# A change to a kernel

A Trainium2 kernel in Tile for eight cores. Each change is traced through the code before it is run; then its result is given, and at the end why.

## The inputs

From the reference program:

~~~python
D_MODEL = 1024
BATCH = 1
SEQ = 512
DEPTH = 2
CHUNK = 64
Q_BLOCK = 128
P_DIM = 256
MLA_HEADS = 8
MLA_NOPE = 64
MLA_ROPE = 32
MLA_V = 64
Q_LORA = 256
KV_LORA = 256
ROPE_BASE = 10000.0
SB_HEADS = 8
SB_DIM = 64
FOX_HEADS = 16
FOX_DIM = 64
D_FF = ((-(-8 * D_MODEL // 3)) + 255) // 256 * 256
DEEPNORM_ALPHA = (2.0 * DEPTH) ** 0.25
DEEPNORM_BETA = (8.0 * DEPTH) ** -0.25
N_EVEN = (DEPTH + 1) // 2
N_ODD = DEPTH // 2
IN_A = Q_LORA + KV_LORA + MLA_ROPE
IN_B = 3 * SB_HEADS * SB_DIM
IN_C = 3 * FOX_HEADS * FOX_DIM + FOX_HEADS
MIX_A = MLA_HEADS * MLA_V + SB_HEADS * SB_DIM
MIX_C = FOX_HEADS * FOX_DIM
kernel_name = "hybrid_mla_stickbreak_fox_deepnorm"
_drawn_inputs = setup_float32
def setup_float32(seed: int = 0) -> dict:
    key = jax.random.key(0)
    ks = iter(jax.random.split(key, 32))
    def dense(shape, fan_in, scale=1.0):
        return jax.random.normal(next(ks), shape, jnp.float32) * (fan_in ** -0.5) * scale
    def gain(shape):
        return 1.0 + 0.02 * jax.random.normal(next(ks), shape, jnp.float32)
    def bias(shape):
        return 0.02 * jax.random.normal(next(ks), shape, jnp.float32)
    return {
        "x": jax.random.normal(next(ks), (BATCH, SEQ, D_MODEL), jnp.float32),
        "p": jax.random.normal(next(ks), (DEPTH, BATCH, SEQ, P_DIM), jnp.float32),
        "a_w_in": dense((N_EVEN, D_MODEL, IN_A + IN_B), D_MODEL),
        "a_q_norm": gain((N_EVEN, Q_LORA)),
        "a_w_uq": dense((N_EVEN, Q_LORA, MLA_HEADS * (MLA_NOPE + MLA_ROPE)), Q_LORA),
        "a_kv_norm": gain((N_EVEN, KV_LORA)),
        "a_w_ukv": dense((N_EVEN, KV_LORA, MLA_HEADS * (MLA_NOPE + MLA_V)), KV_LORA),
        "a_w_out": dense((N_EVEN, MIX_A, D_MODEL), MIX_A, DEEPNORM_BETA),
        "c_w_in": dense((N_ODD, D_MODEL, IN_C), D_MODEL),
        "c_b_f": jax.random.uniform(next(ks), (N_ODD, FOX_HEADS), jnp.float32, 1.0, 4.0),
        "c_w_out": dense((N_ODD, MIX_C, D_MODEL), MIX_C, DEEPNORM_BETA),
        "ffn_w1": dense((DEPTH, D_MODEL, D_FF), D_MODEL),
        "ffn_w3": dense((DEPTH, D_MODEL, D_FF), D_MODEL),
        "ffn_w2": dense((DEPTH, D_FF, D_MODEL), D_FF, DEEPNORM_BETA),
        "ln1_g": gain((DEPTH, D_MODEL)),
        "ln1_b": bias((DEPTH, D_MODEL)),
        "ln2_g": gain((DEPTH, D_MODEL)),
        "ln2_b": bias((DEPTH, D_MODEL)),
        "ple_w_proj": dense((DEPTH, P_DIM, D_MODEL), P_DIM),
        "ple_w_gate": dense((DEPTH, D_MODEL, D_MODEL), D_MODEL),
        "ple_b_gate": bias((DEPTH, D_MODEL)),
    }
def setup_float32(seed=0):
    import zlib
    import numpy as np
    out = dict(_drawn_inputs(seed))
    spreads = {}
    factors = {'a_q_norm': 8.0, 'a_kv_norm': 8.0, 'ple_b_gate': 8.0}
    for name, (base, spread) in spreads.items():
        noise = np.random.default_rng([zlib.crc32(name.encode()), seed]).standard_normal(out[name].shape)
        drawn = base * np.exp(spread * noise) if base else spread * noise
        out[name] = __import__('jax').numpy.asarray(drawn.astype(out[name].dtype))
    for name, factor in factors.items():
        out[name] = (out[name] * factor).astype(out[name].dtype)
    return out
def setup_inputs():
    return {k: jnp.asarray(v).astype(jnp.bfloat16) for k, v in setup_float32(0).items()}
~~~

## The kernel

This version passes the check below.

~~~python
import numpy as np
from concourse import mybir
import concourse.bass as bass
from concourse.kernels.custom_comms.mesh import tile_mesh_allgather_device, tile_mesh_alltoall_device
BF = mybir.dt.bfloat16
F32 = mybir.dt.float32
FP = mybir.dt.float16
AF = mybir.ActivationFunctionType
ALU = mybir.AluOpType
AX = mybir.AxisListType
SYNC = mybir.DependencyInfo(mybir.DependencyClass.Sync, mybir.DependencyReason.DATA)
RG = [list(range(8))]
ALL = ("core_a", "core_b", "hbm")
ALPHA = float(4.0 ** 0.25)
NEG = -1.0e30
def input_shard_spec():
    return {
        "a_w_uq": (None, None, ALL),
        "a_w_ukv": (None, None, ALL),
        "ffn_w1": (None, None, ALL),
        "ffn_w3": (None, None, ALL),
        "ffn_w2": (None, ALL, None),
    }
def _tables():
    i = np.arange(128)
    p, f = i[:, None], i[None, :]
    t = {}
    t["ident"] = (p == f).astype(np.float32)
    t["negtri"] = -(p >= f).astype(np.float32)
    t["negones"] = -np.ones((128, 128), np.float32)
    t["m_mla"] = np.where(f // 64 <= p // 64, 0.0, NEG).astype(np.float32)
    t["m_cau"] = np.where(f <= p, 0.0, NEG).astype(np.float32)
    t["m_sbT"] = np.where(p < f, 0.0, NEG).astype(np.float32)
    t["m_01"] = (p < f).astype(np.float32)
    e4 = np.zeros((128, 128), np.float32)
    for g in range(4):
        e4[g, g * 32:(g + 1) * 32] = 1.0
    t["e4"] = e4
    for h in range(2):
        s = np.zeros((128, 128), np.float32)
        s[h, :] = 1.0
        s[2 + h, :] = 1.0
        t["sel%d" % h] = s
    import ml_dtypes
    hi = float(np.float32(ALPHA).astype(ml_dtypes.bfloat16))
    t["ah"] = t["ident"] * hi
    t["al"] = t["ident"] * (ALPHA - hi)
    t["tri"] = (p <= f).astype(np.float32)
    t["gm"] = (p % 32 == f % 32).astype(np.float32) * 0.25
    msc = np.zeros((128, 128), np.float32)
    msc[2:4, 0] = -1.0
    msc[:, 1] = -0.5
    t["misc"] = msc
    bfc = np.concatenate([t[k] for k in BNAMES], axis=1)
    inv = 1.0 / (10000.0 ** (np.arange(0, 32, 2, dtype=np.float32) / 32))
    ang = np.arange(512, dtype=np.float32)[:, None] * inv[None, :].astype(np.float32)
    c, s = np.cos(ang), np.sin(ang)
    krt = np.concatenate([c, c, -s, s], axis=1).astype(np.float32)
    qrt = np.concatenate([c, c, s, s], axis=1).T
    return bfc, krt, np.ascontiguousarray(qrt).astype(np.float32)
BNAMES = ["ident", "negtri", "negones", "m_mla", "m_cau", "m_sbT", "m_01", "e4", "sel0", "sel1", "ah", "al", "tri", "gm", "misc"]
class PEW:
    def __init__(self, eng):
        self.eng, self.t = eng, 0.0
    def _cost(self, o, rhs, mul):
        n = 1
        for d in o.shape[1:]:
            n *= d
        c = max(n / 2400.0, 0.027) + 0.002
        if rhs.dtype == F32:
            c *= 4
        self.t += c * mul
    def matmul(self, o, l, r, **kw):
        m = o.shape[0]
        self._cost(o, r, m / 128.0 if m in (32, 64) else 1.0)
        return self.eng.matmul(o, l, r, **kw)
    def transpose(self, o, i, ident):
        self._cost(o, i, 1.0)
        return self.eng.transpose(o, i, ident)
class Proc:
    def __init__(self, gen, ready=0.0, parent=None, rank=0):
        self.gen, self.ready, self.parent, self.kids, self.rank = gen, ready, parent, 0, rank
def run_procs(pe, procs, idle):
    live = list(procs)
    while live:
        p = min(live, key=lambda q: (max(q.ready, pe.t), q.ready, q.rank))
        if p.ready > pe.t:
            idle(p.ready - pe.t)
            pe.t = max(pe.t, p.ready)
        try:
            y = next(p.gen)
        except StopIteration:
            live.remove(p)
            if p.parent is not None:
                p.parent.kids -= 1
                p.parent.ready = max(p.parent.ready, pe.t)
                if p.parent.kids == 0:
                    live.append(p.parent)
            continue
        if isinstance(y, list):
            live.remove(p)
            p.kids, p.ready = len(y), pe.t
            live.extend(Proc(g, pe.t, p, p.rank + j * 0.01) for j, g in enumerate(y))
        elif isinstance(y, tuple):
            p.ready = max(pe.t, y[1])
        else:
            p.ready = pe.t + y
def kernel(tc, ins, outs):
    nc = tc.nc
    out = outs[0]
    pe, act, dve, pool = PEW(nc.tensor), nc.scalar, nc.vector, nc.gpsimd
    bfc, krt, qrt = _tables()
    import ml_dtypes
    d_id = nc.inline_tensor(np.ascontiguousarray(bfc[:, 0:128]).astype(ml_dtypes.bfloat16), name="c_id")
    d_bfc = nc.inline_tensor(np.ascontiguousarray(bfc[:, 128:]).astype(ml_dtypes.bfloat16), name="c_bf")
    d_krt = nc.inline_tensor(krt, name="c_krt")
    d_qrt = nc.inline_tensor(qrt, name="c_qrt")
    pid = nc.partition_id()
    with tc.sbuf_pool(name="sb", bufs=1) as sb, tc.psum_pool(name="ps", bufs=1) as ps:
        def T(shape, dt, name, tag=None, bufs=1):
            return sb.tile(shape, dt, name=name, tag=tag or name, bufs=bufs)
        EV = {}
        def PT(name, tag="S", shape=(128, 512), dt=F32):
            return ps.tile(list(shape), dt, name=name, tag=tag, bufs={"S": 3, "T": 2, "A": 2, "D": 1}[tag])
        def after(d, ev):
            if ev is not None:
                tc.add_manual_dep(d.ins, ev.ins.name, SYNC, reason="paced load")
        def ld(o, i, ev=None):
            d = nc.sync.dma_start(out=o, in_=i)
            after(d, ev)
            return d
        ci = T([128, 128], BF, "ci")
        cb = T([128, 128 * (len(BNAMES) - 1)], BF, "cb")
        C = {n: cb[:, (i - 1) * 128:i * 128] for i, n in enumerate(BNAMES)}
        C["ident"] = ci[:]
        idh = T([128, 128], FP, "idh")
        krs = T([64, 64], F32, "krs")
        qrs = T([128, 512], F32, "qrs")
        x_own = T([64, 1024], BF, "x_own")
        xin = ins["x"][0]
        act.dma_start(out=ci[:], in_=d_id[:, :])
        for h in range(2):
            ld(x_own[h * 32:(h + 1) * 32, :], xin[bass.ds(pid * 32 + h * 256, 32), :])
        wc = T([128, 8, 544], BF, "wc")
        wcv = ins["a_w_in"][0][:, 0:544].rearrange("(k p) n -> p k n", p=128)
        ld(wc[:, 0:4, :], wcv[:, 0:4, :])
        for h in range(2):
            act.dma_start(out=krs[h * 32:(h + 1) * 32, :], in_=d_krt[bass.ds(pid * 32 + h * 256, 32), :])
        ld(wc[:, 4:8, :], wcv[:, 4:8, :])
        xoT = T([128, 8, 64], BF, "xoT")
        xsend = T([128, 2, 8, 32], BF, "xsend")
        xall0 = [T([128, 8, 8, 32], BF, "xin%d" % h, tag="xall%d" % h) for h in range(2)]
        wout, gate, proj, w1, w3, w2 = {}, {}, {}, {}, {}, {}
        vec4 = T([4, 5, 2, 256], BF, "vec4")
        p_own = T([128, 256], BF, "p_own")
        wfx = T([128, 8, 386], BF, "wfx")
        bfb = T([1, 130], BF, "bfb")
        onesrow = T([1, 128], BF, "onesrow")
        nhalf = T([128, 1], F32, "nhalf")
        nmask = T([128, 1], F32, "nmask")
        tri = T([128, 128], F32, "tri")
        ones32 = T([128, 128], F32, "ones32")
        gmat = T([128, 128], F32, "gmat")
        aid = T([128, 128], F32, "aid")
        pool.memset(nhalf[:], -0.5)
        eps = T([1, 1], F32, "eps")
        pool.memset(eps[:], 1e-5)
        pool.memset(bfb[:, 0:128], 0.0)
        pool.memset(onesrow[:], 1.0)
        pool.memset(ones32[:], 1.0)
        def p_wout(l):
            wout[l] = t = T([128, 8, 1024], BF, "wout%d" % l, tag="wout")
            if l == 0:
                v = ins["a_w_out"][0].rearrange("(j r p) n -> j p r n", j=2, p=64)
                return [(t[j * 64:(j + 1) * 64, q * 4:q * 4 + 4, :], v[j][:, q * 4:q * 4 + 4, :]) for q in range(2) for j in range(2)]
            v = ins["c_w_out"][0].rearrange("(k p) n -> p k n", p=128)
            return [(t[:, q:q + 2, :], v[:, q:q + 2, :]) for q in range(0, 8, 2)]
        def p_big(dst, key, name, src, tag, nk=8, step=2):
            dst[key] = t = T([128, nk, 1024], BF, name, tag=tag)
            v = src.rearrange("(k p) n -> p k n", p=128)
            return [(t[:, q:q + step, :], v[:, q:q + step, :]) for q in range(0, nk, step)]
        def p_w13(l):
            r = []
            for d, n in ((w1, "w1"), (w3, "w3")):
                d[l] = t = T([128, 8, 352], BF, "%s_%d" % (n, l), tag=n)
                v = ins["ffn_" + n][l].rearrange("(k p) n -> p k n", p=128)
                r += [(t[:, q * 4:q * 4 + 4, :], v[:, q * 4:q * 4 + 4, :]) for q in range(2)]
            return r
        def p_w2(l):
            w2[l] = c = T([128, 3, 1024], BF, "w2_%d" % l, tag="w2")
            return [(c[:, 0:2, :], ins["ffn_w2"][l][0:256, :].rearrange("(k p) n -> p k n", p=128)),
                    (c[0:96, 2, :], ins["ffn_w2"][l][256:352, :])]
        def p_vec():
            return [(vec4[:, j, :, :], ins[n].rearrange("l (g f) -> g l f", g=4))
                    for j, n in enumerate(["ln1_g", "ln1_b", "ln2_g", "ln2_b", "ple_b_gate"])]
        def p_own_rows():
            return [(p_own[(l * 2 + h) * 32:(l * 2 + h + 1) * 32, :], ins["p"][l, 0, bass.ds(pid * 32 + h * 256, 32), :])
                    for l in range(2) for h in range(2)]
        def p_wfx():
            cw = ins["c_w_in"][0]
            r = [(wfx[:, :, j * 128:(j + 1) * 128], cw[:, bass.ds(pid * 128 + 1024 * j, 128)].rearrange("(k p) n -> p k n", p=128)) for j in range(3)]
            r.append((wfx[:, :, 384:386], cw[:, bass.ds(pid * 2 + 3072, 2)].rearrange("(k p) n -> p k n", p=128)))
            r.append((bfb[:, 128:130], ins["c_b_f"][0:1, bass.ds(pid * 2, 2)]))
            return r
        def fetch(ev, *lists):
            for l in lists:
                for o, i in l:
                    ld(o, i, ev)
        pool.tensor_copy(idh[:], C["ident"])
        pool.tensor_scalar(out=aid[:], in0=C["ident"], scalar1=ALPHA, scalar2=None, op0=ALU.mult)
        uqs = T([128, 2, 128], FP, "uqs")
        ukvs = T([128, 2, 128], FP, "ukvs")
        gqf = T([128, 2, 2], F32, "gqf")
        def prep_small():
            dve.tensor_copy(gqf[:], gq[:])
            for f in range(2):
                dve.tensor_scalar(out=uqs[:, f, 0:96], in0=uq[:, f, :], scalar1=gqf[:, 0, f:f + 1], scalar2=float(96.0 ** -0.5), op0=ALU.mult, op1=ALU.mult)
                dve.tensor_scalar(out=uqs[:, f, 96:112], in0=uqs[:, f, 80:96], scalar1=-1.0, scalar2=None, op0=ALU.mult)
                dve.tensor_copy(uqs[:, f, 112:128], uqs[:, f, 64:80])
                dve.tensor_scalar(out=ukvs[:, f, :], in0=ukv[:, f, :], scalar1=gqf[:, 1, f:f + 1], scalar2=None, op0=ALU.mult)
            dve.tensor_copy(tri[:], C["tri"])
            dve.tensor_copy(gmat[:], C["gm"])
            dve.tensor_copy(nmask[:], C["misc"][:, 0:1])
        EXG = {}
        cTa = T([128, 8, 320], FP, "cTa")
        wsb = T([128, 8, 3, 64], BF, "wsb")
        uq = T([128, 2, 96], BF, "uq")
        ukv = T([128, 2, 128], BF, "ukv")
        gq = T([128, 2, 2], BF, "gq")
        def proc_c():
            yield ("at", 13.0)
            tp = PT("tp_xo", "T", (128, 1024), BF)
            for k in range(8):
                pe.transpose(tp[:, k * 64:(k + 1) * 64], x_own[:, k * 128:(k + 1) * 128], C["ident"][0:64, 0:64])
            EV["xs"] = dve.tensor_copy(xsend[:].rearrange("p h k t -> p k h t"), tp[:, 0:512].rearrange("p (k h t) -> p k h t", k=8, h=2))
            dve.tensor_copy(xoT[:].rearrange("p k t -> p (k t)"), tp[:, 0:512])
            for h in range(2):
                tile_mesh_allgather_device(tc, xall0[h][:].rearrange("p r k t -> p r (k t)"), xsend[:, h].rearrange("p k t -> p (k t)"),
                                           "R p f -> S p R f", replica_groups=RG, stream="AB"[h])
            for j in range(3):
                ld(wsb[:, :, j, :], ins["a_w_in"][0][:, bass.ds(pid * 64 + 544 + 512 * j, 64)].rearrange("(k p) n -> p k n", p=128), EV["xs"])
            ld(cb[:], d_bfc[:, :], EV["xs"])
            ld(gq[:, 0, :], ins["a_q_norm"][0].rearrange("(f p) -> p f", p=128), EV["xs"])
            ld(gq[:, 1, :], ins["a_kv_norm"][0].rearrange("(f p) -> p f", p=128), EV["xs"])
            ld(uq[:], ins["a_w_uq"][0].rearrange("(f p) n -> p f n", p=128), EV["xs"])
            ld(ukv[:], ins["a_w_ukv"][0].rearrange("(f p) n -> p f n", p=128), EV["xs"])
            yield ("at", 15.0)
            cps = PT("cps", "A")
            kps_ = PT("krps", "A")
            for q in range(2):
                for k in range(q * 4, q * 4 + 4):
                    st, sp_ = (k == 0), (k == 7)
                    pe.matmul(cps[0:64, 0:256], xoT[:, k, :], wc[:, k, 0:256], start=st, stop=sp_, skip_group_check=True)
                    pe.matmul(cps[64:128, 0:256], xoT[:, k, :], wc[:, k, 256:512], start=st, stop=sp_, skip_group_check=True)
                for k in range(q * 4, q * 4 + 4):
                    pe.matmul(kps_[0:64, 0:32], xoT[:, k, :], wc[:, k, 512:544], start=(k == 0), stop=(k == 7))
                if q == 0:
                    yield ("at", 16.6)
            junk = T([128, 256], BF, "junk", bufs=2)
            ss = T([128, 1], F32, "ss")
            act.activation(junk[:], cps[:, 0:256], AF.Square, scale=1.0 / 16, accum_out=ss[:])
            msq = T([128, 1], F32, "msq")
            dve.tensor_scalar(out=msq[:], in0=ss[:], scalar1=1e-6, scalar2=None, op0=ALU.add)
            rr = T([128, 1], F32, "rr")
            pool.tensor_tensor(out=rr[:], in0=msq[:], in1=nhalf[:], op=ALU.pow)
            krt_ = T([64, 128], FP, "krtile")
            pool.memset(krt_[:, 0:64], 0.0)
            ka = T([64, 32], F32, "ka")
            kb_ = T([64, 32], F32, "kb_")
            dve.tensor_tensor(out=ka[:], in0=kps_[0:64, 0:32], in1=krs[:, 0:32], op=ALU.mult)
            dve.tensor_tensor(out=kb_[:, 0:16], in0=kps_[0:64, 16:32], in1=krs[:, 32:48], op=ALU.mult)
            dve.tensor_tensor(out=kb_[:, 16:32], in0=kps_[0:64, 0:16], in1=krs[:, 48:64], op=ALU.mult)
            dve.tensor_tensor(out=krt_[:, 64:96], in0=ka[:], in1=kb_[:], op=ALU.add)
            dve.tensor_tensor(out=krt_[:, 96:128], in0=ka[:], in1=kb_[:], op=ALU.add)
            cn = T([128, 256], FP, "cn")
            dve.tensor_scalar(out=cn[:], in0=cps[:, 0:256], scalar1=rr[:, 0:1], scalar2=None, op0=ALU.mult)
            yield 2.5
            tp = PT("tp_c", "T", (128, 1024), FP)
            for f in range(2):
                pe.transpose(tp[:, f * 128:(f + 1) * 128], cn[:, f * 128:(f + 1) * 128], idh[:])
            pe.transpose(tp[:, 256:320], krt_[:], idh[0:64, 0:64])
            cT = T([128, 320], FP, "cT")
            ev_c = dve.tensor_copy(cT[:], tp[:, 0:320])
            tile_mesh_allgather_device(tc, cTa[:], cT[:], "R p f -> S p R f", replica_groups=RG, stream="C")
            EXG["c"] = pe.t + 4.8
            prep_small()
            fetch(ev_c, [(qrs[64:128, :], d_qrt[:, :])], p_wout(0), p_vec(), p_w13(0))
            yield ("at", 30.0)
            prep_vectors()
        qTs, kTs = T([64, 512], BF, "qTs"), T([64, 512], BF, "kTs")
        vs = T([128, 4, 64], BF, "vs")
        qTm, kTm = T([128, 512], FP, "qTm"), T([128, 512], FP, "kTm")
        vm = T([128, 4, 64], FP, "vm")
        qTf, kTf = T([128, 512], BF, "qTf"), T([128, 512], BF, "kTf")
        vf = T([128, 4, 128], BF, "vf")
        sp4 = T([128, 4, 4], F32, "sp4")
        spc = T([128, 3, 4], F32, "spc")
        a4 = T([4, 512], BF, "a4")
        sbsp = {}
        infl = []
        vb = T([128, 5, 2, 256], F32, "vb")
        def prep_vectors():
            for j in range(4):
                t = PT("vps%d" % j, "A")
                pe.matmul(t[:], C["e4"][0:4, :], vec4[:, j].rearrange("p l f -> p (l f)"), start=True, stop=True)
                (act.copy if j % 2 else dve.tensor_copy)(vb[:, j].rearrange("p l f -> p (l f)"), t[:])
        pT = T([128, 2, 128], BF, "pT")
        phalf = {}
        def prep_p():
            yield ("at", 56.0)
            tp = PT("tp_p", "T", (128, 1024), BF)
            for f in range(2):
                pe.transpose(tp[:, f * 128:(f + 1) * 128], p_own[:, f * 128:(f + 1) * 128], C["ident"])
            dve.tensor_copy(pT[:].rearrange("p f t -> p (f t)"), tp[:, 0:256])
            for l in range(2):
                for h in range(2):
                    t = PT("pp%d%d" % (l, h), "A")
                    i = l * 2 + h
                    for f in range(2):
                        for g in range(4):
                            pe.matmul(t[g * 32:(g + 1) * 32, 0:256], pT[:, f, i * 32:(i + 1) * 32], proj[l][:, f, g * 256:(g + 1) * 256],
                                      start=(f == 0), stop=(f == 1), tile_position=(0, g * 32), skip_group_check=True)
                    d = T([128, 256], F32, "ph%d%d" % (l, h))
                    act.activation(d[:], t[:, 0:256], AF.Copy, scale=0.5)
                    phalf[l, h] = d
        def sb_qkv(h):
            hs = slice(h * 256, (h + 1) * 256)
            xa = xall0[h]
            yield ("at", 20.5 if h == 0 else 22.0)
            qk = PT("sbqk", "S")
            for k in range(8):
                pe.matmul(qk[:, 0:256].rearrange("p (r t) -> p r t", r=8), wsb[:, k, 0:2, :].rearrange("p j n -> p (j n)"), xa[:, :, k, :], start=(k == 0), stop=(k == 7))
            act.activation(qTs[:, hs], qk[0:64, 0:256], AF.Copy, scale=0.125)
            dve.tensor_copy(kTs[:, hs], qk[64:128, 0:256])
            yield 0
            v = PT("sbv", "S")
            for b in range(2):
                for k in range(8):
                    for r in range(4):
                        pe.matmul(v[r * 32:(r + 1) * 32, b * 64:(b + 1) * 64], xa[:, b * 4 + r, k, :], wsb[:, k, 2, :],
                                  start=(k == 0 and b == 0), stop=(k == 7), tile_position=(0, r * 32), skip_group_check=True)
            dve.tensor_copy(vs[:, h * 2:h * 2 + 2, :].rearrange("p b n -> p (b n)"), v[:, 0:128])
        def sb_softplus(h):
            yield 0.5
            Z = {}
            nkb = h * 2 + 2
            for pr in range(nkb // 2):
                z = PT("sbz%d" % pr, "SSA"[h + pr])
                for j in range(2):
                    kb = pr * 2 + j
                    c0 = 128 if kb == h * 2 + 1 else 0
                    Z[kb] = (z, j * 256, c0)
                    pe.matmul(z[:, j * 256 + c0:(j + 1) * 256], kTs[:, kb * 128:(kb + 1) * 128], qTs[:, h * 256 + c0:(h + 1) * 256],
                              start=(j == 0), stop=False, skip_group_check=True)
            sp = T([128, nkb, 256], BF, "sbsp%d" % h)
            for kb in range(nkb):
                z, o, c0 = Z[kb]
                act.activation(sp[:, kb, c0:256], z[:, o + c0:o + 256], AF.Softplus)
                if kb >= h * 2:
                    dve.tensor_tensor(out=sp[:, kb, c0:c0 + 128], in0=sp[:, kb, c0:c0 + 128], in1=C["m_01"], op=ALU.mult)
            sbsp[h] = (sp, Z, nkb)
            yield (2.8 if h == 0 else 2.0)
        def sb_exp(h):
            sp, Z, nkb = sbsp[h]
            A = T([128, nkb, 256], BF, "sba%d" % h)
            for kb in range(nkb - 1, -1, -1):
                z, o, c0 = Z[kb]
                if kb >= h * 2:
                    pe.matmul(z[:, o + c0:o + c0 + 128], C["ident"], C["m_sbT"], start=False, stop=False, skip_group_check=True)
                for k2 in range(nkb - 1, kb, -1):
                    c2 = Z[k2][2]
                    pe.matmul(z[:, o + c2:o + 256], C["negones"], sp[:, k2, c2:256], start=False, stop=False, skip_group_check=True)
                pe.matmul(z[:, o + c0:o + 256], C["negtri"], sp[:, kb, c0:256], start=False, stop=True, skip_group_check=True)
            for z, o, n in ([(Z[0][0], 0, 2)] if h == 0 else [(Z[2][0], 2, 2), (Z[0][0], 0, 2)]):
                if o == h * 2:
                    act.activation(A[:, o, :], z[:, 0:256], AF.Exp)
                    act.activation(A[:, o + 1, 128:256], z[:, 384:512], AF.Exp)
                else:
                    act.activation(A[:, o:o + 2, :].rearrange("p k t -> p (k t)"), z[:, 0:512], AF.Exp)
            sbsp[h] = (A, Z, nkb)
            yield 0
        def sb_pv(h, O):
            A, Z, nkb = sbsp[h]
            for kb in range(nkb):
                c0 = Z[kb][2]
                pe.matmul(O[64:128, c0:256], vs[:, kb, :], A[:, kb, c0:256], start=(kb == 0), stop=(kb == nkb - 1), skip_group_check=True)
        def mla_qkv(h):
            hs = slice(h * 256, (h + 1) * 256)
            def cr(f, j):
                o = f * 128 + j * 64 + h * 32
                return cTa[:, :, o:o + 32]
            yield ("at", EXG["c"])
            qp = PT("mq", "S")
            for f in range(2):
                pe.matmul(qp[:, 0:256].rearrange("p (r t) -> p r t", r=8), uqs[:, f, :], cr(f, 0), start=(f == 0), stop=(f == 1))
            act.copy(qTm[0:64, hs], qp[0:64, 0:256])
            dve.tensor_tensor(out=qTm[64:128, hs], in0=qp[64:128, 0:256], in1=qrs[64:128, hs], op=ALU.mult)
            kp = PT("mk", "S")
            for f in range(2):
                pe.matmul(kp[0:64, 0:256].rearrange("p (r t) -> p r t", r=8), ukvs[:, f, 0:64], cr(f, 1), start=(f == 0), stop=(f == 1))
            act.copy(kTm[0:64, hs], kp[0:64, 0:256])
            pool.tensor_copy(kTm[64:128, hs].rearrange("p (r t) -> p r t", r=8), cTa[64:128, :, 256 + h * 32:256 + h * 32 + 32])
            for b in range(2):
                for f in range(2):
                    o = f * 128 + 64 + h * 32
                    for r in range(4):
                        pe.matmul(kp[r * 32:(r + 1) * 32, 256 + b * 64:256 + (b + 1) * 64], cTa[:, b * 4 + r, o:o + 32], ukvs[:, f, 64:128],
                                  start=(f == 0), stop=(f == 1), tile_position=(0, r * 32), skip_group_check=True)
            dve.tensor_copy(vm[:, h * 2:h * 2 + 2, :].rearrange("p b n -> p (b n)"), kp[:, 256:384])
        def softmax_block(h, b, q_ap, k_ap, mask, aug, v_of, O, o0, nm):
            Q = h * 2 + b
            n = (Q + 1) * 128
            yield 0
            while len(infl) >= 3:
                yield 0.2
            infl.append(1)
            S = PT("S" + nm, "S")
            pe.matmul(S[:, 0:n], q_ap, k_ap(n), start=True, stop=False, skip_group_check=True)
            if aug is not None:
                pe.matmul(S[:, 0:n], aug, a4[:, 0:n], start=False, stop=False, skip_group_check=True)
            pe.matmul(S[:, n - 128:n], C["ident"], mask, start=False, stop=True, skip_group_check=True)
            st = T([128, 4], F32, "st", bufs=6)
            dve.reduce_max(st[:, 1:2], S[:, 0:n], axis=AX.X, negate=True)
            dt_, id_ = (FP, idh[:]) if nm == "m" else (BF, C["ident"])
            P = T([128, 512], dt_, "P", bufs=4)
            act.activation(P[:, 0:n], S[:, 0:n], AF.Exp, bias=st[:, 1:2], accum_out=st[:, 2:3])
            dve.reciprocal(st[:, 3:4], st[:, 2:3])
            dve.tensor_scalar(out=P[:, 0:n], in0=P[:, 0:n], scalar1=st[:, 3:4], scalar2=None, op0=ALU.mult)
            yield 1.3 + n / 512.0 * 1.3
            infl.pop()
            tp = PT("tp_P", "T", (128, 1024), dt_)
            for kb in range(Q + 1):
                pe.transpose(tp[:, kb * 128:(kb + 1) * 128], P[:, kb * 128:(kb + 1) * 128], id_)
            Pt = T([128, 512], dt_, "Pt", bufs=4)
            if b == 0:
                dve.tensor_copy(Pt[:, 0:n], tp[:, 0:n])
            else:
                act.copy(Pt[:, 0:n], tp[:, 0:n])
            yield 0.3 + n / 512.0 * 0.3
            for kb in range(Q + 1):
                pe.matmul(O[o0:o0 + 64, b * 128:(b + 1) * 128], v_of(kb), Pt[:, kb * 128:(kb + 1) * 128],
                          start=(kb == 0), stop=(kb == Q), skip_group_check=True)
        xw = {}
        def exch_o(h, l, O):
            s = T([128, 256], BF, "osend%d" % h)
            EV["o", h, l] = dve.tensor_copy(s[:], O[:, 0:256])
            r = T([128, 8, 32], BF, "orecv%d_%d" % (h, l))
            tile_mesh_alltoall_device(tc, r[:], s[:].rearrange("p (s t) -> p s t", s=8), replica_groups=RG, stream="AB"[h])
            return r
        def layer_norm(Y, l, which, h):
            st6 = T([128, 6], F32, "st6", bufs=2)
            dve.bn_stats(st6[:], Y[:, 0:256])
            st2 = T([128, 2], F32, "st2", bufs=2)
            dve.bn_aggr(st2[:], st6[:])
            dve.scalar_tensor_tensor(out=st2[:, 1:2], in0=st2[:, 0:1], scalar=st2[:, 0:1], in1=st2[:, 1:2], op0=ALU.mult, op1=ALU.add)
            yield 1.1
            pe.matmul(Y[:, 256:258], gmat[:], st2[:], start=False, stop=True, skip_group_check=True)
            ms = T([128, 4], F32, "ms", bufs=2)
            dve.tensor_copy(ms[:, 0:2], Y[:, 256:258])
            dve.scalar_tensor_tensor(out=ms[:, 2:3], in0=ms[:, 0:1], scalar=ms[:, 0:1], in1=ms[:, 1:2], op0=ALU.mult, op1=ALU.subtract, reverse1=True)
            rs = T([128, 1], F32, "rs", bufs=2)
            pool.tensor_tensor(out=rs[:], in0=ms[:, 2:3], in1=nhalf[:], op=ALU.pow)
            t = T([128, 256], F32, "lnt", bufs=2)
            dve.scalar_tensor_tensor(out=t[:], in0=Y[:, 0:256], scalar=ms[:, 0:1], in1=vb[:, which * 2, l, :], op0=ALU.subtract, op1=ALU.mult)
            xb = T([128, 256], BF, "xb", bufs=2)
            dve.scalar_tensor_tensor(out=xb[:], in0=t[:], scalar=rs[:, 0:1], in1=vb[:, which * 2 + 1, l, :], op0=ALU.mult, op1=ALU.add)
            yield 1.9
            def full():
                x = T([128, 256], F32, "xres%d" % h, bufs=2)
                dve.scalar_tensor_tensor(out=x[:], in0=t[:], scalar=rs[:, 0:1], in1=vb[:, which * 2 + 1, l, :], op0=ALU.mult, op1=ALU.add)
                return x
            return xb, full
        def to_featmajor(xb, h, nm):
            tp = PT("tp_" + nm, "T", (128, 1024), BF)
            for c in range(2):
                pe.transpose(tp[:, c * 128:(c + 1) * 128], xb[:, c * 128:(c + 1) * 128], C["ident"])
            s = T([128, 2, 4, 32], BF, "fm%d" % h, bufs=2)
            EV["x", h] = dve.tensor_copy(s[:].rearrange("p c g t -> p (c g t)"), tp[:, 0:256])
            return s
        def gather_fm(s, h):
            r = T([128, 8, 2, 4, 32], BF, "xall%d" % h, bufs=1)
            tile_mesh_allgather_device(tc, r[:].rearrange("p r c g t -> p r (c g t)"), s[:].rearrange("p c g t -> p (c g t)"),
                                       "R p f -> S p R f", replica_groups=RG, stream="AB"[h])
            return r
        def out_proj(h, l, r, xres):
            Y = PT("Y", "A")
            if l == 0:
                for j, n in enumerate(("ah", "al")):
                    for g in range(4):
                        pe.matmul(Y[g * 32:(g + 1) * 32, 0:256], C[n][0:64, h * 32:(h + 1) * 32], x_own[:, g * 256:(g + 1) * 256],
                                  start=(j == 0), stop=False, tile_position=(0, g * 32), skip_group_check=True)
            else:
                pe.matmul(Y[:, 0:256], aid[:], xres[:], start=True, stop=False, skip_group_check=True)
            pe.matmul(Y[:, 257:258], ones32[0:1, :], eps[:], start=False, stop=False, skip_group_check=True)
            for k in range(8):
                for g in range(4):
                    pe.matmul(Y[g * 32:(g + 1) * 32, 0:256], r[:, k, :], wout[l][:, k, g * 256:(g + 1) * 256],
                              start=False, stop=(k == 7), tile_position=(0, g * 32), skip_group_check=True)
            return Y
        def ffn(h, l, xa):
            u = T([128, 3, 256], BF, "u%d" % h)
            for m in range(3):
                M = 128 if m < 2 else 96
                yield 0
                ab = PT("ab", "S")
                for j, w in enumerate((w1[l], w3[l])):
                    for kc in range(8):
                        g, c = kc // 2, kc % 2
                        pe.matmul(ab[0:M, j * 256:(j + 1) * 256].rearrange("p (r t) -> p r t", r=8), w[:, kc, m * 128:m * 128 + M], xa[:, :, c, g, :],
                                  start=(kc == 0), stop=(kc == 7), skip_group_check=True)
                th = T([128, 256], F32, "th", bufs=2)
                act.activation(th[0:M, :], ab[0:M, 0:256], AF.Tanh, scale=0.5)
                v = T([128, 256], F32, "vv", bufs=2)
                dve.scalar_tensor_tensor(out=v[0:M, :], in0=th[0:M, :], scalar=1.0, in1=ab[0:M, 0:256], op0=ALU.add, op1=ALU.mult)
                dve.scalar_tensor_tensor(out=u[0:M, m, :], in0=v[0:M, :], scalar=0.5, in1=ab[0:M, 256:512], op0=ALU.mult, op1=ALU.mult)
            s = T([128, 8, 8, 32], BF, "fsend%d" % h)
            for bp in range(4):
                yield (0.6 if bp == 0 else 0)
                f2 = PT("f2", "S")
                for m in range(3):
                    M = 128 if m < 2 else 96
                    for j in range(2):
                        blk = bp * 2 + j
                        pe.matmul(f2[:, j * 256:(j + 1) * 256], w2[l][0:M, m, blk * 128:(blk + 1) * 128], u[0:M, m, :],
                                  start=(m == 0 and j == 0), stop=(m == 2), skip_group_check=True)
                o = s[:, :, bp * 2:bp * 2 + 2, :].rearrange("p s b t -> p b s t")
                i = f2[:].rearrange("p (b s t) -> p b s t", b=2, s=8)
                if bp % 2 == 0:
                    act.copy(o, i)
                else:
                    EV["f", h] = dve.tensor_copy(o, i)
            r = T([128, 8, 8, 32], BF, "frecv%d" % h)
            tile_mesh_alltoall_device(tc, r[:].rearrange("p r b t -> p r (b t)"), s[:].rearrange("p s b t -> p s (b t)"), replica_groups=RG, stream="AB"[h])
            return r
        def ffn_sum(h, r, xres):
            Y = PT("Y2", "A")
            pe.matmul(Y[:, 0:256], aid[:], xres[:], start=True, stop=False, skip_group_check=True)
            pe.matmul(Y[:, 257:258], ones32[0:1, :], eps[:], start=False, stop=False, skip_group_check=True)
            for R in range(8):
                for c in range(2):
                    for g in range(4):
                        pe.matmul(Y[g * 32:(g + 1) * 32, c * 128:(c + 1) * 128], r[:, R, g * 2 + c, :], C["ident"],
                                  start=False, stop=(R == 7), tile_position=(0, g * 32), skip_group_check=True)
            return Y
        def ple(h, l, x2, fm):
            Gp = PT("G", "A")
            pe.matmul(Gp[:, 0:256], C["e4"][0:4, :], vec4[:, 4, l, :], start=True, stop=False, skip_group_check=True)
            for kc in range(8):
                g_, c = kc // 2, kc % 2
                for g in range(4):
                    pe.matmul(Gp[g * 32:(g + 1) * 32, 0:256], fm[:, c, g_, :], gate[l][:, kc, g * 256:(g + 1) * 256],
                              start=False, stop=(kc == 7), tile_position=(0, g * 32), skip_group_check=True)
            th = T([128, 256], F32, "gth", bufs=2)
            act.activation(th[:], Gp[:, 0:256], AF.Tanh, scale=0.5)
            dve.scalar_tensor_tensor(out=th[:], in0=th[:], scalar=1.0, in1=phalf[l, h][:], op0=ALU.add, op1=ALU.mult)
            xb = T([128, 256], BF, "xb", bufs=2)
            dve.tensor_tensor(out=xb[:], in0=th[:], in1=x2[:], op=ALU.add)
            yield 1.4
            def full():
                x3 = T([128, 256], F32, "xres%d" % h, bufs=2)
                dve.tensor_tensor(out=x3[:], in0=th[:], in1=x2[:], op=ALU.add)
                return x3
            return xb, full
        def fox_qkv(h, xa):
            hs = slice(h * 256, (h + 1) * 256)
            def rh(kc):
                return xa[:, :, kc % 2, kc // 2, :]
            qk = PT("fqk", "S")
            for j in range(2):
                for kc in range(8):
                    pe.matmul(qk[:, j * 256:(j + 1) * 256].rearrange("p (r t) -> p r t", r=8), wfx[:, kc, j * 128:(j + 1) * 128], rh(kc), start=(kc == 0), stop=(kc == 7), skip_group_check=True)
            act.activation(qTf[:, hs], qk[:, 0:256], AF.Copy, scale=0.125)
            dve.tensor_copy(kTf[:, hs], qk[:, 256:512])
            yield 0
            v = PT("fv", "S")
            for b in range(2):
                pe.matmul(v[:, b * 130:b * 130 + 130], onesrow[:], bfb[:], start=True, stop=False, skip_group_check=True)
                for kc in range(8):
                    for r in range(4):
                        pe.matmul(v[r * 32:(r + 1) * 32, b * 130:b * 130 + 130], xa[:, b * 4 + r, kc % 2, kc // 2, :], wfx[:, kc, 256:386],
                                  start=False, stop=(kc == 7), tile_position=(0, r * 32), skip_group_check=True)
            vv = v[:, 0:260].rearrange("p (b n) -> p b n", b=2)
            for d in range(2):
                act.activation(sp4[:, h * 2:h * 2 + 2, d * 2:d * 2 + 2], vv[:, :, 128:130], AF.Softplus, scale=-1.0)
            dve.tensor_copy(vf[:, h * 2:h * 2 + 2, :], vv[:, :, 0:128])
            for b in range(2):
                Q = h * 2 + b
                if Q == 0:
                    dve.tensor_copy(spc[:, 0, :], sp4[:, 0, :])
                elif Q < 3:
                    dve.tensor_tensor(out=spc[:, Q, :], in0=spc[:, Q - 1, :], in1=sp4[:, Q, :], op=ALU.add)
            yield 0.9
            c4 = PT("c4", "A")
            for b in range(2):
                Q = h * 2 + b
                if Q:
                    pe.matmul(c4[0:4, b * 128:(b + 1) * 128], spc[:, Q - 1, :], ones32[:], start=(b == 0), stop=False, skip_group_check=True)
                pe.matmul(c4[0:4, b * 128:(b + 1) * 128], sp4[:, Q, :], tri[:], start=(Q == 0), stop=True, skip_group_check=True)
            hi = T([4, 256], BF, "hi4", bufs=2)
            dve.tensor_copy(hi[:], c4[0:4, 0:256])
            dve.scalar_tensor_tensor(out=a4[:, hs], in0=hi[:], scalar=nmask[0:4, :], in1=c4[0:4, 0:256], op0=ALU.mult, op1=ALU.add)
        def fox_block_gens(h, O):
            r = []
            for b in range(2):
                for hd in range(2):
                    Q = h * 2 + b
                    r.append(softmax_block(h, b, qTf[hd * 64:(hd + 1) * 64, Q * 128:(Q + 1) * 128], lambda n, hd=hd: kTf[hd * 64:(hd + 1) * 64, 0:n],
                                           C["m_cau"], C["sel%d" % hd][0:4, :], lambda kb, hd=hd: vf[:, kb, hd * 64:(hd + 1) * 64], O, hd * 64, "f"))
            return r
        def half_prog(h):
            yield from sb_qkv(h)
            yield from sb_softplus(h)
            yield from sb_exp(h)
            yield from mla_qkv(h)
            O = PT("O", "A")
            yield 0.8
            yield [softmax_block(h, b, qTm[:, (h * 2 + b) * 128:(h * 2 + b + 1) * 128], lambda n: kTm[:, 0:n], C["m_mla"], None,
                                 lambda kb: vm[:, kb, :], O, 0, "m") for b in range(2)]
            sb_pv(h, O)
            r = exch_o(h, 0, O)
            loads("o0", h)
            yield 3.6
            xres = None
            for l in range(2):
                Y = out_proj(h, l, r, xres)
                xb, full = yield from layer_norm(Y, l, 0, h)
                xa = gather_fm(to_featmajor(xb, h, "x1"), h)
                x1 = full()
                loads("x1_%d" % l, h)
                yield 4.8
                fr = yield from ffn(h, l, xa)
                loads("f%d" % l, h)
                yield 4.8
                Y = ffn_sum(h, fr, x1)
                xb, full = yield from layer_norm(Y, l, 1, h)
                fm = to_featmajor(xb, h, "x2")
                x2 = full()
                yield 0.5
                xb, full = yield from ple(h, l, x2, fm)
                if l == 0:
                    xa = gather_fm(to_featmajor(xb, h, "x3"), h)
                    xres = full()
                    loads("x3", h)
                    yield 4.8
                    yield from fox_qkv(h, xa)
                    O = PT("O", "A")
                    yield 0.9
                    yield fox_block_gens(h, O)
                    r = exch_o(h, 1, O)
                    loads("o1", h)
                    yield 3.6
            fin = T([128, 8, 256], BF, "xall%d" % h, bufs=1)
            tile_mesh_allgather_device(tc, fin[:], xb[:], "R p f -> S p R f", replica_groups=RG, stream="AB"[h])
            for g in range(4):
                (nc.sync if g % 2 else act).dma_start(out=out[0, h * 256:(h + 1) * 256, g * 256:(g + 1) * 256].rearrange("(r t) f -> t r f", r=8), in_=fin[g * 32:(g + 1) * 32])
        pend = {}
        def loads(stage, h):
            key = (stage, h)
            if key == ("o0", 0):
                g = pend["gate0"] = p_big(gate, 0, "gate0", ins["ple_w_gate"][0], "gate")
                fetch(EV["o", 0, 0], p_w2(0), g[:2])
            elif key == ("o0", 1):
                fetch(EV["o", 1, 0], pend["gate0"][2:], p_big(proj, 0, "proj0", ins["ple_w_proj"][0], "proj0", nk=2))
            elif key == ("x1_0", 0):
                fetch(EV["x", 0], p_own_rows(), p_big(proj, 1, "proj1", ins["ple_w_proj"][1], "proj1", nk=2), p_wfx())
            elif key == ("x1_0", 1):
                w = pend["wout1"] = p_wout(1)
                fetch(EV["x", 1], w[:2])
            elif key == ("f0", 0):
                fetch(EV["f", 0], pend["wout1"][2:])
            elif key == ("f0", 1):
                w = pend["w13"] = p_w13(1)
                fetch(EV["f", 1], w[:2])
            elif key == ("x3", 0):
                fetch(EV["x", 0], pend["w13"][2:])
            elif key == ("x3", 1):
                fetch(EV["x", 1], p_w2(1))
                pend["gate1"] = p_big(gate, 1, "gate1", ins["ple_w_gate"][1], "gate")
            elif key == ("o1", 0):
                fetch(EV["o", 0, 1], pend["gate1"][:2])
            elif key == ("o1", 1):
                fetch(EV["o", 1, 1], pend["gate1"][2:])
        dum = T([128, 512], BF, "dum")
        pool.memset(dum[:], 0.0)
        dps = PT("dps", "D")
        def idle(t):
            for _ in range(int((t - 0.3) * 0.7 / 0.215)):
                pe.eng.matmul(dps[0:32, :], dum[:, 0:32], dum[:], start=True, stop=True, skip_group_check=True)
        pe.t = 12.0
        with tc.manual_schedule(engines={mybir.EngineType.PE}):
            run_procs(pe, [Proc(proc_c(), 0), Proc(half_prog(0), 0, None, 1), Proc(half_prog(1), 0, None, 2), Proc(prep_p(), 0, None, 3)], idle)
~~~

## The check

Each version is built for the chip and then run in the instruction-level simulator with its race detector on. The run must end, and the outputs must be finite and agree with the reference within bounds. A version can fail by a data race, a semaphore race, a deadlock, NaN or inf, wrong values, a read of memory that it has not written, or a refusal by the build. The simulator fills memory that was never written with NaN and refuses most reads of bytes that still belong to an earlier tile. Tile gives a tile its slot at its first write; tiles of one tag take their slots in the order in which the code first writes them, while other ready work may be reordered; a deadlock over slots is found when the kernel is built.

## Change 1, to the kernel above

~~~diff
--- before.py
+++ after.py
@@ -63,6 +63,7 @@
     def __init__(self, eng):
         self.eng, self.t = eng, 0.0
     def _cost(self, o, rhs, mul):
+        mul *= 1.5
         n = 1
         for d in o.shape[1:]:
             n *= d
@@ -121,7 +122,7 @@
             return sb.tile(shape, dt, name=name, tag=tag or name, bufs=bufs)
         EV = {}
         def PT(name, tag="S", shape=(128, 512), dt=F32):
-            return ps.tile(list(shape), dt, name=name, tag=tag, bufs={"S": 3, "T": 2, "A": 2, "D": 1}[tag])
+            return ps.tile(list(shape), dt, name=name, tag=tag, bufs={"S": 4, "T": 2, "A": 2}[tag])
         def after(d, ev):
             if ev is not None:
                 tc.add_manual_dep(d.ins, ev.ins.name, SYNC, reason="paced load")
@@ -284,9 +285,9 @@
             tile_mesh_allgather_device(tc, cTa[:], cT[:], "R p f -> S p R f", replica_groups=RG, stream="C")
             EXG["c"] = pe.t + 4.8
             prep_small()
-            fetch(ev_c, [(qrs[64:128, :], d_qrt[:, :])], p_wout(0), p_vec(), p_w13(0))
-            yield ("at", 30.0)
-            prep_vectors()
+            fetch(ev_c, [(qrs[64:128, :], d_qrt[:, :])], p_vec(), p_wout(0), p_w13(0))
+            yield ("at", 27.0)
+            yield from prep_vectors()
         qTs, kTs = T([64, 512], BF, "qTs"), T([64, 512], BF, "kTs")
         vs = T([128, 4, 64], BF, "vs")
         qTm, kTm = T([128, 512], FP, "qTm"), T([128, 512], FP, "kTm")
@@ -301,6 +302,7 @@
         vb = T([128, 5, 2, 256], F32, "vb")
         def prep_vectors():
             for j in range(4):
+                yield 1.5
                 t = PT("vps%d" % j, "A")
                 pe.matmul(t[:], C["e4"][0:4, :], vec4[:, j].rearrange("p l f -> p (l f)"), start=True, stop=True)
                 (act.copy if j % 2 else dve.tensor_copy)(vb[:, j].rearrange("p l f -> p (l f)"), t[:])
@@ -345,7 +347,7 @@
             Z = {}
             nkb = h * 2 + 2
             for pr in range(nkb // 2):
-                z = PT("sbz%d" % pr, "SSA"[h + pr])
+                z = PT("sbz%d" % pr, "S")
                 for j in range(2):
                     kb = pr * 2 + j
                     c0 = 128 if kb == h * 2 + 1 else 0
@@ -389,7 +391,9 @@
             def cr(f, j):
                 o = f * 128 + j * 64 + h * 32
                 return cTa[:, :, o:o + 32]
-            yield ("at", EXG["c"])
+            while "c" not in EXG:
+                yield 0.5
+            yield ("at", EXG["c"] + 3.0 * h)
             qp = PT("mq", "S")
             for f in range(2):
                 pe.matmul(qp[:, 0:256].rearrange("p (r t) -> p r t", r=8), uqs[:, f, :], cr(f, 0), start=(f == 0), stop=(f == 1))
@@ -609,13 +613,20 @@
             return r
         def half_prog(h):
             yield from sb_qkv(h)
-            yield from sb_softplus(h)
-            yield from sb_exp(h)
-            yield from mla_qkv(h)
-            O = PT("O", "A")
-            yield 0.8
-            yield [softmax_block(h, b, qTm[:, (h * 2 + b) * 128:(h * 2 + b + 1) * 128], lambda n: kTm[:, 0:n], C["m_mla"], None,
-                                 lambda kb: vm[:, kb, :], O, 0, "m") for b in range(2)]
+            def sb_all():
+                if h:
+                    yield ("at", 31.0)
+                yield from sb_softplus(h)
+                yield from sb_exp(h)
+            def mla_all(box):
+                yield from mla_qkv(h)
+                box.append(PT("O", "A"))
+                yield 0.9
+                yield [softmax_block(h, b, qTm[:, (h * 2 + b) * 128:(h * 2 + b + 1) * 128], lambda n: kTm[:, 0:n], C["m_mla"], None,
+                                     lambda kb: vm[:, kb, :], box[0], 0, "m") for b in range(2)]
+            box = []
+            yield [sb_all(), mla_all(box)]
+            O = box[0]
             sb_pv(h, O)
             r = exch_o(h, 0, O)
             loads("o0", h)
@@ -682,10 +693,12 @@
                 fetch(EV["o", 1, 1], pend["gate1"][2:])
         dum = T([128, 512], BF, "dum")
         pool.memset(dum[:], 0.0)
-        dps = PT("dps", "D")
         def idle(t):
-            for _ in range(int((t - 0.3) * 0.7 / 0.215)):
-                pe.eng.matmul(dps[0:32, :], dum[:, 0:32], dum[:], start=True, stop=True, skip_group_check=True)
+            n = int((t - 0.3) / 0.43)
+            if n > 0:
+                dps = PT("dps", "T")
+                for _ in range(n):
+                    pe.eng.matmul(dps[0:32, :], dum[:, 0:32], dum[:], start=True, stop=True, skip_group_check=True)
         pe.t = 12.0
         with tc.manual_schedule(engines={mybir.EngineType.PE}):
             run_procs(pe, [Proc(proc_c(), 0), Proc(half_prog(0), 0, None, 1), Proc(half_prog(1), 0, None, 2), Proc(prep_p(), 0, None, 3)], idle)
~~~

### Trace

1. The hunks, in order.
- `_cost`: `mul *= 1.5`. It scales the Python clock `pe.t`, and so the PE emission order.
- `PT`: tag "S" goes from 3 to 4 slots, tag "D" is gone; "T" 2 and "A" 2 stay.
- `proc_c`: load order of `p_vec` and `p_wout`; the time for `prep_vectors` goes from 30.0 to 27.0 and it becomes a generator.
- `prep_vectors`: `yield 1.5` before each of four "A" tiles `vps0..3`.
- `sb_softplus`: every `z` now takes tag "S".
- `mla_qkv`: a loop until "c" is in `EXG`, plus 3.0 for half 1.
- `half_prog`: stick-breaking and MLA run as two sibling children; `O` comes through `box`.
- `idle`: a fresh `dps` on tag "T" for each idle gap.

2. PSUM space. 4 + 2 + 2 = 8 tiles of one 2 KiB bank each; the Trainium skill gives 8 banks per partition. It fits exactly.

3. `dps` on "T": can it block? Every "T" tile is written in one unbroken PE burst and then read by DVE or ACT; none needs PE work after a yield. `dps` itself is only written and never read. A later "T" tile waits only for copies or finished matmuls. Closed.

4. Tag "S": tiles needing later PE work are the `z` tiles, 1 for half 0 and 2 for half 1, three at most out of 4 slots. `mq`, `mk`, `S`, `ab`, `f2` are written in one burst and freed by ACT, DVE. `P` has 4 slots and `infl` allows 3 in flight. Closed.

5. Nested lists in `run_procs`: `mla_all` is removed, gets `kids = 2`, is appended again when they end, then ends and decrements the `kids` of `half_prog`. `box[0]` is set before the blocks start, and `sbsp[h]` holds `A` before `sb_pv`. Closed.

6. Tag "A" has 2 slots. Which tiles need PE work after a yield? `O` (first written by the first value matmul, finished by `sb_pv`) and `Y` (after `yield 1.1` comes `pe.matmul(Y[:, 256:258], gmat[:], ...)`). PE order is fixed by `tc.manual_schedule`. Question: is a `vps` emitted while both an unfinished `O` and an unfinished `Y` hold the slots? The Python clock decides, so it is run by hand.

7. Costs with the 1.5: n=128 0.083, n=256 0.163, n=384 0.243, n=512 0.323; m=64 halves and m=32 quarters; n=64 at m=32 is 0.010875. `run_procs` chooses by (max(ready, t), ready, rank).
- `proc_c`: 13.0, 15.0, 16.6 to 17.339, then 19.839 to 20.0485; `EXG["c"]` = 24.8485; next at 27.
- Half 0 `sb_qkv`: 20.5 + 1.304 = 21.804, + 0.696 = 22.5. Half 1 (ready 22.0) goes next: 23.804. Children of half 0: `sb_all0` ready 24.304, `mla_all0` 24.8485. Half 1 finishes `v` at 24.5.
- `sb_all0` writes `z` until 24.746, ready 27.546. `sb_all1` waits for 31, `mla_all1` for 27.8485.
- `mla_all0`: 24.8485 + 0.663 = 25.5115, ready 26.4115. Its blocks: b0 to 26.5775 (ready 28.2025), b1 to 26.8235 (ready 28.7735).

8. Middle part.
- 27: the vector process meets the first `yield 1.5`, ready 28.5.
- 27.546: `sb_exp(0)` costs 0.495, to 28.041. `mla_all1` (ready 27.8485) then to 28.704, ready 29.604. `sb_all0` ends.
- b0 of half 0 transposes to 28.787, ready 29.162. `vps0` to 29.110, ready 30.61. b1 transposes to 29.276, ready 29.726. b0 writes `O` of half 0, to 29.3175.
- 29.604: half 1 blocks start: Q=2 to 29.930 (ready 32.205), Q=3 to 30.336 (ready 32.936).
- b1 of half 0 (29.726) finishes its values at 30.419. Half 0 resumes: `sb_pv` 0.123, to 30.542. `exch_o`, then `yield 3.6`: ready 34.142.
- `vps1` at 30.61, to 30.933, ready 32.433. The first `O` needs only its DVE copy by now, so a slot comes free.

9. Last part.
- `sb_all1`: 31, then 0.5, then `z` tiles 31.5 to 32.072, ready 34.072.
- Q=2 transposes to 32.454, ready 32.979. `vps2` (ready 32.433) to 32.777, ready 34.277.
- Q=3 transposes 32.936 to 33.268, ready 33.868. Q=2 values to 33.3925: this is the first write of `O` of half 1, which takes an "A" slot. Q=3 values to 34.034. The parent still has `sb_all1` outstanding, so `sb_pv(1)` is not emitted.
- 34.072: `sb_exp(1)` costs 0.166 + 0.329 + 0.409 + 0.572 = 1.476, to 35.548; its `yield 0` makes it ready at 35.548.
- Candidates: half 0 (34.142), vectors (34.277), `sb_all1` (35.548). All compare equal in max(ready, t), so ready decides and half 0 goes first: `out_proj` writes `Y`, the second "A" slot, costing 0.326 + 0.174 + 1.304, to 37.352. `layer_norm` yields 1.1: ready 38.452.
- Next is the vector process (34.277): `vps3` is emitted.

10. State at `vps3`. `O` of half 1 is held and its release needs `sb_pv(1)` (and the copy after it), emitted only after `sb_all1` ends at its 35.548 turn. `Y` of half 0 is held and its release needs the `gmat` matmul, emitted after 38.452. Both are PE instructions behind `pe.matmul(t[:], C["e4"]...)` for `vps3` in the fixed PE order. `vps3` needs a third "A" slot out of 2. It waits on `O` or `Y`, each of which waits on PE work queued behind `vps3`: a cycle.

11. Could the margin be an error? The deciding comparison is 34.142 against 34.277: 30.542 + 3.6 against 32.777 + 1.5, and all terms come from the printed constants. It is Python arithmetic, not hardware timing, so the same order results on every build. The earlier code emitted all four `vps` in one turn, with no gap in which two long-lived tiles could take the slots.

12. Other places. `vb[:, 0]` and `vb[:, 1]` are written before `layer_norm` reads them, and `vec4` and `C["e4"]` are loaded by tracked DMAs, so no unwritten read appears before the cycle. The `z` accumulation flags are unchanged.

13. Weighing: the one fault found is the "A" slot cycle at `vps3`, certain from the emission order and met while the build assigns slots, before any simulation. The forecast is a deadlock found at build time.

Verdict before the run: it deadlocks (chance of passing: 4 in 100).

### Result

The version deadlocked.

~~~text
concourse.bass_interp.DeadlockException: Deadlock detected!
Tile vps3_701 (needed by I-702, InstMatmult from kernel.py::77) is waiting for a slot of tag 'A' of pool 'ps' (bufs=2); all of that tag's slots are held by O_548, Y_654.
If the tiles on a line above must be live at the same time, raise bufs= for their tag or give some of them another tag.
Core 0, ins I-703, InstTensorCopy from kernel.py::308 deadlocked waiting for instruction I-702, InstMatmult from kernel.py::77 to complete in instruction I-703
Core 0, ins I-704, InstMatmult from kernel.py::77 deadlocked waiting for instruction I-702, InstMatmult from kernel.py::77 to start in instruction I-704
Core 0, ins I-705, InstMatmult from kernel.py::77 deadlocked waiting for instruction I-704, InstMatmult from kernel.py::77 to start in instruction I-705
Core 0, ins I-709, InstTensorCopy from kernel.py::450 deadlocked waiting for instruction I-707, InstMatmult from kernel.py::77 to complete in instruction I-709
Core 0, ins I-709, InstTensorCopy from kernel.py::450 deadlocked waiting for instruction I-706, InstMatmult from kernel.py::77 to complete in instruction I-709
Core 0, ins I-715, InstRemoteDMABroadcastHostgenTriggerAnt from custom_comms/mesh.py::144 deadlocked waiting for instruction I-709, InstTensorCopy from kernel.py::450 to complete in instruction I-715
Core 0, ins I-716, InstRemoteWaitInc from custom_comms/mesh.py::156 deadlocked waiting for instruction I-715, InstRemoteDMABroadcastHostgenTriggerAnt from custom_comms/mesh.py::144 to complete in instruction I-716
Core 0, ins I-718, InstDMACopy from kernel.py::130 deadlocked waiting for instruction I-7
~~~

## Trying a fix

Step 10 found it: vps3_701 waits in I-702 while O_548 and Y_654 hold both "A" slots; the new `yield 1.5` exposed it. One-burst tiles must avoid "A", where each half needs a slot. Tag "T" holds only bursts, so `vps` and `pp` go there.

~~~diff
--- before.py
+++ after.py
@@ -304,5 +304,5 @@
             for j in range(4):
                 yield 1.5
-                t = PT("vps%d" % j, "A")
+                t = PT("vps%d" % j, "T")
                 pe.matmul(t[:], C["e4"][0:4, :], vec4[:, j].rearrange("p l f -> p (l f)"), start=True, stop=True)
                 (act.copy if j % 2 else dve.tensor_copy)(vb[:, j].rearrange("p l f -> p (l f)"), t[:])
@@ -317,5 +317,5 @@
             for l in range(2):
                 for h in range(2):
-                    t = PT("pp%d%d" % (l, h), "A")
+                    t = PT("pp%d%d" % (l, h), "T")
                     i = l * 2 + h
                     for f in range(2):
~~~

After `proc_c`, only the halves use "A", and each keeps at most one tile across later PE work, so two slots suffice. The moved tiles occupy one bank each, like `dps`, and need only ACT or DVE to be released. PSUM stays at eight banks, and the Python clock and PE order are unchanged. A later cycle or a race hidden by this deadlock remains the risk, and a pass is likelier than not. Chance of passing: 83 in 100.

The patched version passed the check.

The run confirms that "T" can take the vector tiles. The patch cures the fault for the check (not run on a chip) and keeps change 1 whole. `vps` and `pp` now share two slots with the transposes and `dps`. "One-burst tiles must avoid "A"" is false: `G` and `c4` are such tiles and stay there. No run tested the `pp` hunk alone, so its need is unproven.

## Why change 1 failed

The deciding rule, from the message and the code: a slot request cannot be met if every release stands behind it in the order that `tc.manual_schedule` fixes on PE. In the kernel that passed before the change, all four `vps` were emitted in one turn. Each needed only a copy to be freed, and no half could write `O` or `Y` in between.

On a chip. The build stops while the instructions are being ordered, so no program exists and nothing reaches a chip.

The trace in hindsight. The forecast was right, and by the true cause: step 9 decided it with 34.142 against 34.277, and step 10 named the two holders that the message prints. The costs in step 7, `sb_exp(1)` at 0.166 + 0.738 + 0.572 = 1.476, and `out_proj` at 1.804 all hold.

Step 8 has one order wrong. After the Q=2 scores end at 29.930, the Q=3 block first meets its `yield 0`, which makes it ready at 29.930, so b1 of half 0 (29.726) goes first, to 30.013. Q=3 then runs to 30.419 and is ready at 33.019, not 32.936.

Steps 9 and 10 inherit this. The Q=2 values (32.979) precede the Q=3 transposes, the Q=3 values end at 34.2015 and not 34.034, `sb_exp(1)` ends at 35.6775 and not 35.548, `out_proj` ends at 37.4815 and not 37.352, and `layer_norm` is ready at 38.5815 and not 38.452. The times 30.542 and 32.777 are unchanged, so 34.142 still precedes 34.277 and the finding stands. The list of candidates in step 9 is also short: it leaves out `mla_all` of half 1, ready at 34.2015 by the corrected clock. Its turn falls between half 0 and the vector process, and it ends there without emitting any PE work, so `vps3` still follows `out_proj`.

Step 6 answers its question with only "`O` ... and `Y`"; that list is short. `cps` and `krps` are also tag A and continue after `yield ("at", 16.6)`. They finish by 17.339, long before `vps0`, so the finding stands.

The result settles step 11's doubt about the margin: half 0 did go before `vps3`, as computed. Step 13 counted only one fault, and the patched version, with the same Python clock and PE order, showed none.

To carry over. When a change moves the turns in which tiles are first written under a fixed PE order, as a new yield, cost or ready time does, run the scheduler's clock by hand and check at each tile's first write whether all slots of its tag are held by tiles whose release needs PE work that is emitted later.
